# A change to a kernel

A Trainium2 kernel in Tile. Each change is traced through the code before it is run; then its result is given, and at the end why.

## The inputs

From the reference program:

~~~python
D_MODEL = 2048
BATCH = 1
SEQ = 256
DEPTH = 2
N_MIXERS = 2
CHUNK = 128
GMLP_EXPAND = 2
GMLP_WIDTH = GMLP_EXPAND * D_MODEL
GMLP_GROUPS = 16
GMLP_GROUP_DIM = GMLP_WIDTH // GMLP_GROUPS
SB_HEAD_DIM = 128
SB_HEADS = D_MODEL // SB_HEAD_DIM
SB_WIDTH = SB_HEADS * SB_HEAD_DIM
Q_BLOCK = 128
N_A = (DEPTH + 1) // 2
N_B = DEPTH // 2
EPS = 1e-6
kernel_name = "hybrid_gmlp_stickbreaking_trunk"
_drawn_inputs = setup_inputs
def setup_inputs(seed: int = 0) -> dict:
    key = jax.random.key(seed)
    ks = jax.random.split(key, 12)
    f32 = jnp.float32
    x = jax.random.normal(ks[0], (BATCH, SEQ, D_MODEL), f32)
    norm_g = 1.0 + 0.02 * jax.random.normal(ks[1], (DEPTH, D_MODEL), f32)
    a_w_in = jax.random.normal(ks[2], (N_A, D_MODEL, 3 * GMLP_WIDTH), f32) * D_MODEL ** -0.5
    a_v_norm_g = 1.0 + 0.02 * jax.random.normal(ks[3], (N_A, GMLP_WIDTH), f32)
    a_w_s = jax.random.normal(ks[4], (N_A, GMLP_GROUPS, CHUNK, CHUNK), f32) * (0.5 * CHUNK ** -0.5)
    a_b_s = 1.0 + 0.1 * jax.random.normal(ks[5], (N_A, GMLP_GROUPS, CHUNK), f32)
    a_w_out = jax.random.normal(ks[6], (N_A, GMLP_WIDTH, D_MODEL), f32) * GMLP_WIDTH ** -0.5
    b_w_in = jax.random.normal(ks[7], (N_B, D_MODEL, 4 * SB_WIDTH), f32) * D_MODEL ** -0.5
    b_w_out = jax.random.normal(ks[8], (N_B, SB_WIDTH, D_MODEL), f32) * SB_WIDTH ** -0.5
    final_g = 1.0 + 0.02 * jax.random.normal(ks[9], (D_MODEL,), f32)
    return {"x": x, "norm_g": norm_g, "a_w_in": a_w_in, "a_v_norm_g": a_v_norm_g,
            "a_w_s": a_w_s, "a_b_s": a_b_s, "a_w_out": a_w_out,
            "b_w_in": b_w_in, "b_w_out": b_w_out, "final_g": final_g}
def setup_inputs(seed=0):
    import zlib
    import numpy as np
    out = dict(_drawn_inputs(seed))
    spreads = {}
    factors = {'norm_g': 3.383, 'a_v_norm_g': 8.0, 'final_g': 2.786}
    for name, (base, spread) in spreads.items():
        noise = np.random.default_rng([zlib.crc32(name.encode()), seed]).standard_normal(out[name].shape)
        drawn = base * np.exp(spread * noise) if base else spread * noise
        out[name] = __import__('jax').numpy.asarray(drawn.astype(out[name].dtype))
    for name, factor in factors.items():
        out[name] = (out[name] * factor).astype(out[name].dtype)
    return out
~~~

## The kernel

This version passes the check below. Parts that the changes do not touch are left out, as marked.

~~~python
from contextlib import ExitStack
import concourse.bass as bass
import concourse.tile as tile
from concourse import mybir
from concourse.masks import make_identity
from concourse._compat import with_exitstack
F32 = mybir.dt.float32
F32R = mybir.dt.float32r
BF16 = mybir.dt.bfloat16
AF = mybir.ActivationFunctionType
ALU = mybir.AluOpType
# ... lines 12 to 19 stand in the diff
    nc = tc.nc
    PSUM = bass.MemoryType.PSUM
    NT, D = x.shape[1], x.shape[2]
    S = NT * P
    W = a_w_out.shape[0]
    G = wst.shape[1]
    GD = W // G
    H = D // P
    KD = D // P
    NC = D // CB
    NV = W // CB
    TPB = CB // P
    GPB = CB // GD
    QS = float(P) ** -0.5
    const = ctx.enter_context(tc.tile_pool(name="const", bufs=1))
    big = ctx.enter_context(tc.tile_pool(name="big", bufs=1))
    wraw = ctx.enter_context(tc.tile_pool(name="wraw", bufs=3))
    wspl = ctx.enter_context(tc.tile_pool(name="wspl", bufs=5))
    sraw = ctx.enter_context(tc.tile_pool(name="sraw", bufs=1))
    jk = ctx.enter_context(tc.tile_pool(name="jk", bufs=2))
    ps_acc = ctx.enter_context(tc.tile_pool(name="ps_acc", bufs=5, space=PSUM))
    ps_ms = ctx.enter_context(tc.tile_pool(name="ps_ms", bufs=3, space=PSUM))
    ident = const.tile([P, P], F32, name="ident")
    make_identity(nc, ident)
    half = const.tile([P, NT], F32, name="half")
    nc.vector.memset(half, -0.5)
    tbl = const.tile([P, NT], F32, name="tbl")
    nc.scalar.activation(tbl, half, AF.Gelu_apprx_tanh)
    warm = jk.tile([P, CB], BF16, tag="junk", name="warm")
    nc.vector.memset(warm, 0.0)
    for i in range(WARM):
        wps = ps_acc.tile([P, CB], F32, tag="acc", name=f"wps{i}")
        nc.tensor.matmul(wps, warm[:, 0:P], warm, start=True, stop=True)
    NG = 2 * KD
    cols = const.tile([P, NG + G], F32, name="cols")
    nc.scalar.dma_start(cols, gcols)
    ssq = const.tile([P, NT, 3, NV], F32, name="ssq")
    es = const.tile([P, CB], F32, name="es")
    def f(ap):
        return ap.bitcast(F32)
    def rstd(idx, nparts, n, name):
        tot = const.tile([P, NT], F32, name=f"{name}_tot")
        nc.vector.tensor_reduce(tot, ssq[:, :, idx, 0:nparts], axis=mybir.AxisListType.X, op=ALU.add)
        ms = const.tile([P, NT], F32, name=f"{name}_ms")
        nc.vector.tensor_scalar(ms, tot, 1.0 / n, EPS, op0=ALU.mult, op1=ALU.add)
        r = const.tile([P, NT], F32, name=f"{name}_r")
        nc.gpsimd.tensor_tensor(r, ms, half, op=ALU.pow)
        return r
    def squares(h, c, layer, n):
        for t in range(NT):
            junk = jk.tile([P, CB], BF16, tag="junk", name=f"junk{layer}_{c}_{t}")
            nc.scalar.activation(junk[:, 0:n], h[:, t, c * CB:c * CB + n], AF.Square,
                                 accum_out=ssq[:, t, layer, c:c + 1])
    def cut(raw, n, name):
        hi = wspl.tile([P, 2, CB], F32R, tag="hi", name=f"{name}_hi")
        nc.scalar.copy(hi[:, 0:n], raw[:, 0:n])
        lo = wspl.tile([P, 2, CB], F32R, tag="lo", name=f"{name}_lo")
        nc.vector.tensor_sub(lo[:, 0:n], raw[:, 0:n], f(hi[:, 0:n]))
        return hi, lo
    def terms(acc, lh, ll, hi, lo, first, last):
        nc.tensor.matmul(acc, lh, hi, start=first, stop=False, skip_group_check=True)
        nc.tensor.matmul(acc, lh, lo, start=False, stop=False, skip_group_check=True)
        nc.tensor.matmul(acc, ll, hi, start=False, stop=last, skip_group_check=True)
    class Left:
        def __init__(self, hi, lo):
            self.hi, self.lo, self.s, self.ks = hi, lo, None, 0
        def part(self, k, t):
            sl = slice(t * P, (t + 1) * P)
            return self.hi[:, k, sl], self.lo[:, k, sl]
        def sums(self, ks, out, name):
# ... lines 90 to 101 stand in the diff
            nc.vector.tensor_sub(s2, s1, a11)
            nc.vector.tensor_sub(s4, a12, s2)
            for i, si in enumerate((s1, s2, s3, s4)):
                nc.scalar.copy(out[:, 0, i], si)
                nc.vector.tensor_sub(out[:, 1, i], si, f(out[:, 0, i]))
# ... lines 107 to 125 stand in the diff
            for g, (k0, n) in enumerate(self.groups):
                hi, lo = cut(b[g], n, f"{self.name}_{nm}{g}")
                for kk in range(n):
# ... lines 129 to 134 stand in the diff
                nc.vector.tensor_sub(into[g], b0[g], b1[g])
        def head(self):
            left = self.left
            self.b11, self.b12 = self.load(0, 0), self.load(0, 1)
            self.b22, self.b21 = self.load(1, 1), self.load(1, 0)
            self.a = self.bank("a")
            yield from self.block(self.b11, lambda k: left.part(k, 0), self.a, "p1", True)
            self.minus(self.b11, self.b12, self.b11)
            self.e = self.bank("e")
# ... lines 144 to 150 stand in the diff
                    pass
            a, e = self.a, self.e
            b = self.bank("b")
            nc.scalar.copy(b, a)
            es = jk.tile([P, CB], F32, tag="es", bufs=1, name=f"{self.name}_es")
            nc.scalar.copy(es, e)
            block(b11, lambda k: left.sum_part(1, k), b, "p6")
            c = self.bank("c")
            nc.scalar.copy(c, b)
            self.minus(b12, b22, b12)
            block(b21, lambda k: left.part(off + k, 0), a, "p2")
            nc.vector.tensor_add(b, b, es)
            block(b12, lambda k: left.sum_part(2, k), c, "p7")
            d = self.bank("d")
            nc.scalar.copy(d, c)
            self.minus(b11, b21, b11)
            block(b22, lambda k: left.sum_part(3, k), b, "p3")
            block(b11, lambda k: left.part(off + k, 1), d, "p4")
            nc.vector.tensor_add(c, c, es)
            self.banks = ((a, d), (b, c))
            if self.mid is not None:
                self.mid()
            for _ in self.column(0):
# ... lines 174 to 190 stand in the diff
        tail = pending.pop() if pending else iter(())
        for _ in pair.head():
            next(tail, None)
        flush(tail)
        pair.body()
        pending.append(pair.column(1))
# ... lines 197 to 206 stand in the diff
            nc.sync.dma_start(raw, src(k0, m))
            hi = wspl.tile([P, m, n], F32R, tag="hi", name=f"{name}_{k0}_hi")
            nc.scalar.copy(hi, raw)
            lo = wspl.tile([P, m, n], F32R, tag="lo", name=f"{name}_{k0}_lo")
            nc.vector.tensor_sub(lo, raw, f(hi))
# ... lines 212 to 218 stand in the diff
        def src(k0, n, j):
            n0 = (c0, c1)[j]
            return w3[:, k0:k0 + n, n0:n0 + CB]
        return src
    def block_of(w, n0, n):
        w3 = w.rearrange("(k p) n -> p k n", p=P)
        return lambda k0, m: w3[:, k0:k0 + m, n0:n0 + n]
    def transposed(pt, get):
        for j in range(2):
            for t in range(NT):
                nc.tensor.transpose(pt[:, j, t * P:(t + 1) * P], get(j, t), ident)
    def home(tag, shape, dtype, name):
        return big.tile(shape, dtype, tag=tag, name=name)
    x_hi = home("x_hi", [P, KD, S], F32R, "x0_hi")
    x_lo = home("x_lo", [P, KD, S], F32R, "x0_lo")
# ... lines 234 to 291 stand in the diff
        mixed = {}
        rv = None
        def mixing(b):
            vg = pa.tile([P, CB], F32, tag="vg", name=f"vg{b}")
            nc.gpsimd.dma_start(vg, a_v_norm_g[0:1, b * CB:(b + 1) * CB].to_broadcast([P, CB]))
            ws = pb.tile([P, GPB, P], F32, tag="ws", name=f"ws{b}")
            nc.gpsimd.dma_start(ws, wst[:, b * GPB:(b + 1) * GPB, :])
            nc.gpsimd.affine_select(ws, ws, pattern=[[0, GPB], [1, P]], compare_op=ALU.is_ge, fill=0.0,
                                    base=0, channel_multiplier=-1)
            wh = pb.tile([P, GPB, P], F32R, tag="wh", name=f"wh{b}")
            wl = pb.tile([P, GPB, P], F32R, tag="wl", name=f"wl{b}")
            nc.scalar.copy(wh, ws)
            nc.vector.tensor_sub(wl, ws, f(wh))
            mixed[b] = []
            for t in range(NT):
                vh = pb.tile([P, CB], F32R, tag="vh", name=f"vh{b}_{t}")
                vl = pb.tile([P, CB], F32R, tag="vl", name=f"vl{b}_{t}")
                vs = v[:, t, b * CB:(b + 1) * CB]
                nc.scalar.activation(vh, vs, AF.Identity, scale=rv[:, t:t + 1])
                nc.vector.scalar_tensor_tensor(vl, vs, rv[:, t:t + 1], f(vh), op0=ALU.mult, op1=ALU.subtract)
                mp = ps_ms.tile([P, CB], F32, tag="ms", name=f"mix{b}_{t}")
                for j in range(GPB):
                    o = mp[:, j * GD:(j + 1) * GD]
                    sl = slice(j * GD, (j + 1) * GD)
                    nc.tensor.matmul(o, wh[:, j, :], vh[:, sl], start=True, stop=False)
                    nc.tensor.matmul(o, wh[:, j, :], vl[:, sl], start=False, stop=False)
                    nc.tensor.matmul(o, wl[:, j, :], vh[:, sl], start=False, stop=True)
                ym = pa.tile([P, CB], F32, tag=f"ym{t}", bufs=2, name=f"ym{b}_{t}")
                nc.vector.tensor_mul(ym, mp, vg)
                mixed[b].append(ym)
# ... lines 322 to 328 stand in the diff
                    sl = slice(i * GD, (i + 1) * GD)
                    nc.vector.scalar_tensor_tensor(ym[:, sl], ym[:, sl], cols[:, NG + g:NG + g + 1], sg[:, sl],
                                                   op0=ALU.add, op1=ALU.mult)
            else:
                y = v[:, t, b * CB:(b + 1) * CB]
                nc.scalar.activation(y, bank, AF.Gelu_apprx_tanh, scale=r1[:, t:t + 1])
                nc.vector.tensor_mul(y, y, ym)
        def mid_gu(b):
            nonlocal rv
            if rv is None:
# ... lines 339 to 347 stand in the diff
    with ExitStack() as lo_:
        po = lo_.enter_context(tc.tile_pool(name="po", bufs=1))
        h = po.tile([P, NT, D], F32, name="h")
        nc.sync.dma_start(h, x)
# ... lines 352 to 358 stand in the diff
            transposed(pt, lambda j, t: h[:, t, (k2 * 2 + j) * P:(k2 * 2 + j + 1) * P])
            for j in range(2):
                k = k2 * 2 + j
                g = cols[:, KD + k:KD + k + 1]
# ... lines 363 to 390 stand in the diff
            squares(h, c, 2, CB)
# ... lines 392 to 413 stand in the diff
    keep = pd.tile([P, 2, P], F32, name="keep")
    nc.vector.memset(keep, 1.0)
    def causal(ap):
        nc.gpsimd.affine_select(ap, ap, pattern=[[0, 2], [1, P]], compare_op=ALU.is_gt, fill=0.0,
                                base=0, channel_multiplier=-1)
    causal(keep)
    parts = {}
# ... lines 421 to 442 stand in the diff
            vh = pd.tile([P, CB], F32R, tag="vh", bufs=2, name=f"bvh{hg}")
            vl = pd.tile([P, CB], F32R, tag="vl", bufs=2, name=f"bvl{hg}")
            nc.scalar.activation(vh, bank, AF.Identity, scale=r2[:, 0:1])
            nc.vector.scalar_tensor_tensor(vl, bank, r2[:, 0:1], f(vh), op0=ALU.mult, op1=ALU.subtract)
            parts["v", hg] = None, vh, vl
        else:
            vf = pd.tile([P, CB], F32, tag="vf", bufs=2, name=f"bvf{hg}")
            nc.scalar.activation(vf, bank, AF.Identity, scale=r2[:, 1:2])
            parts["v", hg] = (vf,) + parts["v", hg][1:]
    SA = 2 * S
    SB = 2 * P
    def attention(hg, pr):
        n = f"{hg}_{pr}"
        qf, qh, ql = parts["q", hg]
        kf, kh, kl = parts["k", hg]
        vf, vh, vl = parts["v", hg]
        A = ps_ms.tile([P, 2, S], F32, tag="ms", name=f"zA{n}")
        Bt = ps_ms.tile([P, 2, P], F32, tag="ms", name=f"zB{n}")
        for j in range(2):
            e = pr * 2 + j
            nc.tensor.matmul(A[:, j, :], kh[:, e, 0:P], qh[:, e, :], start=(j == 0), stop=False,
                             skip_group_check=True)
            nc.tensor.matmul(A[:, j, :], kh[:, e, 0:P], ql[:, e, :], start=False, stop=False,
                             skip_group_check=True)
            nc.tensor.matmul(A[:, j, :], kl[:, e, 0:P], qh[:, e, :], start=False, stop=True,
                             skip_group_check=True)
            nc.tensor.matmul(Bt[:, j, :], kf[:, e, :], qf[:, e, :], start=(j == 0), stop=True,
                             skip_group_check=True)
        az = pd.tile([P, SA + SB], F32, tag="az", name=f"az{n}")
        nc.scalar.activation(az[:, 0:SA], A.rearrange("p j t -> p (j t)"), AF.Abs)
        nc.scalar.activation(az[:, SA:], Bt.rearrange("p j t -> p (j t)"), AF.Abs)
        nc.scalar.activation(az, az, AF.Exp, scale=-1.0)
        nc.scalar.activation(az, az, AF.Ln, bias=1.0)
        sp = az
        spA = sp[:, 0:SA].rearrange("p (j t) -> p j t", j=2)
        spB = sp[:, SA:].rearrange("p (j t) -> p j t", j=2)
        nc.vector.scalar_tensor_tensor(sp[:, 0:SA], A.rearrange("p j t -> p (j t)"), 0.0, az[:, 0:SA],
                                       op0=ALU.max, op1=ALU.add)
        nc.vector.scalar_tensor_tensor(sp[:, SA:], Bt.rearrange("p j t -> p (j t)"), 0.0, az[:, SA:],
                                       op0=ALU.max, op1=ALU.add)
        nc.vector.tensor_mul(spA[:, :, 0:P], spA[:, :, 0:P], keep)
        nc.vector.tensor_mul(spB, spB, keep)
        sh = pd.tile([P, SA + SB], F32R, tag="sh", name=f"sh{n}")
# ... lines 486 to 491 stand in the diff
            nc.tensor.matmul(A[:, :, P:S], mones, part[:, SA:], start=False, stop=True,
# ... lines 493 to 509 stand in the diff
            cs = slice(e * P, (e + 1) * P)
            nc.tensor.matmul(O[:, j, :], vh[:, cs], ah[:, j, :], start=(j == 0), stop=False,
                             skip_group_check=True)
            nc.tensor.matmul(O[:, j, :], vl[:, cs], ah[:, j, :], start=False, stop=False,
                             skip_group_check=True)
            nc.tensor.matmul(O[:, j, :], vh[:, cs], al[:, j, :], start=False, stop=False,
                             skip_group_check=True)
            nc.tensor.matmul(O[:, j, P:S], vf[:, cs], aB[:, j, :], start=False, stop=True,
# ... lines 518 to 531 stand in the diff
    run(qk_pair(1, lambda: heads(0)))
    run(qk_pair(2, lambda: heads(1)))
    run(v_pair(2))
# ... lines 535 to 564 stand in the diff
    yl = Left(y_hi, y_lo)
    h = home("v", [P, NT, D], F32, "h2")
    nc.sync.dma_start(h, hs)
    CH = CB // 2
    blocks = [(c * CB, CB) for c in range(NC - 1)] + [(D - CB, CH), (D - CH, CH)]
    sqf = const.tile([P, NT, len(blocks)], F32, name="sqf")
    def finish(i, t, acc):
        n0, n = blocks[i]
        hs = h[:, t, n0:n0 + n]
        nc.vector.tensor_add(hs, acc, hs)
        junk = pe.tile([P, CB], BF16, tag="junk", bufs=2, name=f"junkf{i}_{t}")
        nc.scalar.activation(junk[:, 0:n], hs, AF.Square, accum_out=sqf[:, t, i:i + 1])
        nc.vector.tensor_mul(hs, hs, gf[:, n0:n0 + n])
    def store(t):
        tot = const.tile([P, 1], F32, name=f"nf_tot{t}")
        nc.vector.tensor_reduce(tot, sqf[:, t, :], axis=mybir.AxisListType.X, op=ALU.add)
        ms = const.tile([P, 1], F32, name=f"nf_ms{t}")
        nc.vector.tensor_scalar(ms, tot, 1.0 / D, EPS, op0=ALU.mult, op1=ALU.add)
        r = const.tile([P, 1], F32, name=f"nf_r{t}")
        nc.gpsimd.tensor_tensor(r, ms, half[:, 0:1], op=ALU.pow)
        for c in range(NC):
            sl = slice(c * CB, (c + 1) * CB)
            if c == 1:
                nc.scalar.activation(h[:, t, sl], h[:, t, sl], AF.Identity, scale=r)
            else:
# ... lines 590 to 596 stand in the diff
    m = 2 * CB // n
    last = []
    for k0 in range(0, H, m):
        raw = wraw.tile([P, m, n], F32, tag="raw", name=f"f{i}_{k0}_raw")
        nc.sync.dma_start(raw, block_of(b_w_out, n0, n)(k0, m))
        hi = wspl.tile([P, m, n], F32R, tag="hi", name=f"f{i}_{k0}_hi")
        nc.scalar.copy(hi, raw)
        lo = wspl.tile([P, m, n], F32R, tag="lo", name=f"f{i}_{k0}_lo")
        nc.vector.tensor_sub(lo, raw, f(hi))
        last.append((hi, lo))
    for t in range(NT):
        acc = ps_acc.tile([P, CB], F32, tag="acc", name=f"f{i}_acc{t}")
        for k in range(H):
            hi, lo = last[k // m]
            lh, ll = yl.part(k, t)
            terms(acc[:, 0:n], lh, ll, hi[:, k % m, :], lo[:, k % m, :], k == 0, k == H - 1)
        finish(i, t, acc[:, 0:n])
        store(t)
TCKW = {"schedule_with_timeline_sim": True}
_OUT = ((P, 2, 2048), "float32")
def kernel(x, norm_g, a_w_in, a_v_norm_g, a_w_s, a_b_s, a_w_out, b_w_in, b_w_out, final_g):
    import numpy as np
    import concourse.bacc as bacc
    from concourse.bass_utils import run_bass_kernel_spmd
    x, norm_g, a_w_s, a_b_s = (np.asarray(a) for a in (x, norm_g, a_w_s, a_b_s))
    d = x.shape[2]
    laid = {
        "x": x[0].reshape(2, P, d).transpose(1, 0, 2),
        "xt": x[0].T.reshape(d // P, P, 2 * P).transpose(1, 0, 2),
        "gcols": np.concatenate([norm_g.reshape(-1, P), a_b_s[0]]).T,
        "wst": a_w_s[0].transpose(2, 0, 1),
        "a_w_in": a_w_in[0], "a_v_norm_g": a_v_norm_g, "a_w_out": a_w_out[0],
        "b_w_in": b_w_in[0], "b_w_out": b_w_out[0], "final_g": final_g,
# ... lines 630 to 632 left out
    for name, a in laid.items():
        a = np.ascontiguousarray(a)
        arrays[f"in_{name}"] = a
        args.append(nc.dram_tensor(f"in_{name}", a.shape, mybir.dt.from_np(a.dtype), kind="ExternalInput").ap())
    args.append(nc.dram_tensor("out_0", _OUT[0], mybir.dt.from_np(np.dtype(_OUT[1])), kind="ExternalOutput").ap())
# ... lines 638 to 641 left out
~~~

## The check

Each version is built for the chip and then run in the instruction-level simulator with its race detector on. The run must end, and the outputs must be finite and agree with the reference within bounds. A version can fail by a data race, a semaphore race, a deadlock, NaN or inf, wrong values, a read of memory that it has not written, or a refusal by the build. The simulator fills memory that was never written with NaN and refuses most reads of bytes that still belong to an earlier tile. Tile gives a tile its slot at its first write; tiles of one tag take their slots in the order in which the code first writes them, while other ready work may be reordered; a deadlock over slots is found when the kernel is built.

## Change 1, to the kernel above

~~~diff
--- before.py
+++ after.py
@@ -12,8 +12,10 @@
 P = 128
 EPS = 1e-6
 CB = 512
-WARM = 10
-KS = 3
+WARM = 13
+KS_A = 4
+KS_GU = 3
+KS_B = 4
 @with_exitstack
 def trunk_kernel(ctx: ExitStack, tc: tile.TileContext, x, xt, gcols, wst, a_w_in, a_v_norm_g,
                  a_w_out, b_w_in, b_w_out, final_g, out):
@@ -90,12 +92,12 @@
             full = []
             for i in range(2):
                 sl = slice(i * ks, (i + 1) * ks)
-                fl = sraw.tile([P, 4, S], F32, tag=f"b1{i + 1}_0", name=f"{name}_full{i}")
+                fl = sraw.tile([P, 4, S], F32, tag=f"b1{i + 1}_1", name=f"{name}_full{i}")
                 nc.vector.tensor_add(fl[:, 0:ks], f(self.hi[:, sl, :]), f(self.lo[:, sl, :]))
                 full.append(fl)
             a11, a12 = full[0][:, 0:ks, 0:P], full[1][:, 0:ks, 0:P]
             a21, a22 = full[0][:, 0:ks, P:S], full[1][:, 0:ks, P:S]
-            sm = [sraw.tile([P, 2, 4, P], F32, tag=f"b2{i + 1}_0", name=f"{name}_sm{i}") for i in range(2)]
+            sm = [sraw.tile([P, 2, 4, P], F32, tag=f"b2{i + 1}_1", name=f"{name}_sm{i}") for i in range(2)]
             s1, s2, s3, s4 = sm[0][:, 0, 0:ks], sm[0][:, 1, 0:ks], sm[1][:, 0, 0:ks], sm[1][:, 1, 0:ks]
             nc.vector.tensor_add(s1, a21, a22)
             nc.vector.tensor_sub(s3, a11, a21)
@@ -107,19 +109,28 @@
             self.s, self.ks = out, ks
         def sum_part(self, i, k):
             return self.s[:, 0, i, k, :], self.s[:, 1, i, k, :]
+    later = []
+    def after(n, work):
+        later.append([n, work])
+    def tick():
+        for entry in list(later):
+            entry[0] -= 1
+            if entry[0] <= 0:
+                later.remove(entry)
+                entry[1]()
     class Pair:
-        def __init__(self, src, left, nk, name, evac, mid=None):
-            self.src, self.left, self.name, self.ks = src, left, name, left.ks
+        def __init__(self, src, left, nk, name, ks, evac, mid=None):
+            self.src, self.left, self.name, self.ks = src, left, name, ks
             self.evac, self.mid = evac, mid
-            self.rest = range(2 * left.ks, nk)
-            self.groups = [(k, min(2, left.ks - k)) for k in range(0, left.ks, 2)]
+            self.rest = [k for k in range(nk) if k >= 2 * left.ks or k % left.ks >= ks]
+            self.groups = [(k, min(2, ks - k)) for k in range(0, ks, 2)]
         def bank(self, nm):
             return ps_acc.tile([P, CB], F32, tag="acc", name=f"{self.name}_{nm}")
         def load(self, i, j):
             tiles = []
             for g, (k, n) in enumerate(self.groups):
                 raw = sraw.tile([P, n, CB], F32, tag=f"b{i + 1}{j + 1}_{g}", name=f"{self.name}_b{i}{j}_{g}")
-                nc.sync.dma_start(raw, self.src(i * self.ks + k, n, j))
+                nc.sync.dma_start(raw, self.src(i * self.left.ks + k, n, j))
                 tiles.append(raw)
             return tiles
         def block(self, b, part, acc, nm, first=False):
@@ -129,6 +140,7 @@
                     k = k0 + kk
                     lh, ll = part(k)
                     terms(acc, lh, ll, hi[:, kk, :], lo[:, kk, :], first and k == 0, k == self.ks - 1)
+                tick()
                 yield
         def minus(self, into, b0, b1):
             for g in range(len(self.groups)):
@@ -144,7 +156,7 @@
             yield from self.block(self.b11, lambda k: left.sum_part(0, k), self.e, "p5", True)
             self.minus(self.b11, self.b22, self.b11)
         def body(self):
-            left, off = self.left, self.ks
+            left, off = self.left, self.left.ks
             b11, b12, b22, b21 = self.b11, self.b12, self.b22, self.b21
             def block(*args):
                 for _ in self.block(*args):
@@ -174,17 +186,23 @@
                 pass
         def column(self, j):
             left, banks = self.left, self.banks[j]
-            for k0 in self.rest[::2]:
-                raw = wraw.tile([P, 2, CB], F32, tag="raw", name=f"{self.name}_{j}{k0}_raw")
-                nc.sync.dma_start(raw, self.src(k0, 2, j))
-                hi, lo = cut(raw, 2, f"{self.name}_{j}{k0}")
+            for i in range(0, len(self.rest), 2):
+                ks = self.rest[i:i + 2]
+                raw = wraw.tile([P, 2, CB], F32, tag="raw", name=f"{self.name}_{j}{ks[0]}_raw")
+                if ks[1] == ks[0] + 1:
+                    nc.sync.dma_start(raw, self.src(ks[0], 2, j))
+                else:
+                    for kk in range(2):
+                        nc.sync.dma_start(raw[:, kk:kk + 1], self.src(ks[kk], 1, j))
+                hi, lo = cut(raw, 2, f"{self.name}_{j}{ks[0]}")
                 for kk in range(2):
                     for t in range(NT):
-                        lh, ll = left.part(k0 + kk, t)
-                        terms(banks[t], lh, ll, hi[:, kk, :], lo[:, kk, :], False, k0 + kk == self.rest[-1])
-                if k0 + 1 == self.rest[-1]:
+                        lh, ll = left.part(ks[kk], t)
+                        terms(banks[t], lh, ll, hi[:, kk, :], lo[:, kk, :], False, ks[kk] == self.rest[-1])
+                if ks[1] == self.rest[-1]:
                     for t in range(NT):
                         self.evac(j, t, banks[t])
+                tick()
                 yield
     pending = []
     def run(pair):
@@ -197,10 +215,10 @@
     def flush(tail=None):
         for _ in tail if tail is not None else (pending.pop() if pending else ()):
             pass
-    def product(src, left, nk, name, n=CB, before=None):
+    def product(src, left, ks, name, n=CB, before=None):
         banks = [ps_acc.tile([P, CB], F32, tag="acc", name=f"{name}_acc{t}") for t in range(NT)]
         m = 2 * CB // n
-        for k0 in range(0, nk, m):
+        for k0 in ks[::m]:
             if before is not None:
                 before(k0)
             raw = wraw.tile([P, m, n], F32, tag="raw", name=f"{name}_{k0}_raw")
@@ -212,7 +230,9 @@
             for kk in range(m):
                 for t in range(NT):
                     lh, ll = left.part(k0 + kk, t)
-                    terms(banks[t][:, 0:n], lh, ll, hi[:, kk, :], lo[:, kk, :], k0 + kk == 0, k0 + kk == nk - 1)
+                    terms(banks[t][:, 0:n], lh, ll, hi[:, kk, :], lo[:, kk, :],
+                          k0 + kk == ks[0], k0 + kk == ks[-1])
+            tick()
         return [b[:, 0:n] for b in banks]
     def columns(w, c0, c1):
         w3 = w.rearrange("(k p) n -> p k n", p=P)
@@ -234,58 +254,70 @@
     left = Left(x_hi, x_lo)
     v = home("v", [P, NT, W], F32, "v")
     XC = 4
+    raws = ("b11_0", "b12_0", "b22_0", "b21_0")
+    w4 = a_w_in.rearrange("(k p) (c n) -> p k c n", p=P, n=CB)
+    xr = []
     def first(k):
-        if k % XC:
-            return
-        xr = wraw.tile([P, XC, S], F32, tag="raw", name=f"xr{k}")
-        nc.sync.dma_start(xr, xt[:, k:k + XC, :])
-        for i in range(XC):
-            g = cols[:, k + i:k + i + 1]
-            nc.scalar.activation(x_hi[:, k + i, :], xr[:, i, :], AF.Identity, scale=g)
-            nc.vector.scalar_tensor_tensor(x_lo[:, k + i, :], xr[:, i, :], g, f(x_hi[:, k + i, :]),
-                                           op0=ALU.mult, op1=ALU.subtract)
-    with ExitStack() as lv:
-        pv = lv.enter_context(tc.tile_pool(name="pv", bufs=1))
-        banks = [[ps_acc.tile([P, CB], F32, tag="acc", name=f"v0_acc{t}{j}") for t in range(NT)] for j in range(2)]
-        w4 = a_w_in.rearrange("(k p) (c n) -> p k c n", p=P, n=CB)
-        for k in range(KD):
-            first(k)
-            raw = wraw.tile([P, 2, CB], F32, tag="raw", name=f"v0_{k}_raw")
-            nc.sync.dma_start(raw, w4[:, k, NV:NV + 2, :])
-            hi, lo = cut(raw, 2, f"v0_{k}")
-            for j in range(2):
-                for t in range(NT):
-                    lh, ll = left.part(k, t)
-                    terms(banks[j][t], lh, ll, hi[:, j, :], lo[:, j, :], k == 0, k == KD - 1)
-        h = pv.tile([P, NT, D], F32, name="h0")
-        nc.sync.dma_start(h, x)
-        for c in range(NC):
-            squares(h, c, 0, CB)
-        r1 = rstd(0, NC, D, "n0")
-        left.sums(KS, home("xs", [P, 2, 4, KS, P], F32R, "xs0"), "s0")
+        if k % XC == 0:
+            xr.append(sraw.tile([P, XC, S], F32, tag=raws[k // XC], name=f"xr{k}"))
+            for i, n in ((0, 1), (1, XC - 1)) if k == 0 else ((0, XC),):
+                nc.sync.dma_start(xr[-1][:, i:i + n, :], xt[:, k + i:k + i + n, :])
+        g = cols[:, k:k + 1]
+        xk = xr[-1][:, k % XC, :]
+        nc.scalar.activation(x_hi[:, k, :], xk, AF.Identity, scale=g)
+        nc.vector.scalar_tensor_tensor(x_lo[:, k, :], xk, g, f(x_hi[:, k, :]), op0=ALU.mult, op1=ALU.subtract)
     def evac_v(b, t, bank):
         vs = v[:, t, b * CB:(b + 1) * CB]
         nc.scalar.activation(vs, bank, AF.Gelu_apprx_tanh, scale=r1[:, t:t + 1])
         junk = jk.tile([P, CB], BF16, tag="junk", name=f"junkv{b}_{t}")
         nc.scalar.activation(junk, vs, AF.Square, accum_out=ssq[:, t, 1, b:b + 1])
-    for j in range(2):
+    banks = [[ps_acc.tile([P, CB], F32, tag="acc", name=f"v0_acc{t}{j}") for t in range(NT)] for j in range(2)]
+    for k in range(KD // 2):
+        raw = wraw.tile([P, 2, CB], F32, tag="raw", name=f"v0_{k}_raw")
+        if k == 0:
+            for j in range(2):
+                nc.sync.dma_start(raw[:, j], w4[:, k, NV + j, :])
+            first(k)
+        else:
+            first(k)
+            nc.sync.dma_start(raw, w4[:, k, NV:NV + 2, :])
+        hi, lo = cut(raw, 2, f"v0_{k}")
+        for j in range(2):
+            for t in range(NT):
+                lh, ll = left.part(k, t)
+                terms(banks[j][t], lh, ll, hi[:, j, :], lo[:, j, :], k == 0, False)
+    for k in range(KD // 2, KD):
+        first(k)
+    left.sums(KS_A, home("xs", [P, 2, 4, KS_A, P], F32R, "xs0"), "s0")
+    for c in range(NC):
+        hc = sraw.tile([P, NT, CB], F32, tag=raws[c], name=f"h0_{c}")
+        nc.sync.dma_start(hc, x[:, :, c * CB:(c + 1) * CB])
         for t in range(NT):
-            evac_v(j, t, banks[j][t])
+            junk = jk.tile([P, CB], BF16, tag="junk", name=f"junk0_{c}_{t}")
+            nc.scalar.activation(junk, hc[:, t, :], AF.Square, accum_out=ssq[:, t, 0, c:c + 1])
+    r1 = rstd(0, NC, D, "n0")
+    def v_pair0(b):
+        p = Pair(columns(a_w_in, W + b * CB, W + (b + 1) * CB), left, KD, f"v{b}", KS_A,
+                 lambda j, t, bank: evac_v(b + j, t, bank))
+        return p
+    p0 = v_pair0(0)
+    p0.banks, p0.rest = banks, list(range(KD // 2, KD))
+    for _ in p0.column(0):
+        pass
+    pending.append(p0.column(1))
     for b in range(2, NV, 2):
-        run(Pair(columns(a_w_in, W + b * CB, W + (b + 1) * CB), left, KD, f"v{b}",
-                 lambda j, t, bank, b=b: evac_v(b + j, t, bank)))
-    NCH = 4
-    KC = W // P // NCH
-    yc = [None] * NCH
-    def make_yT(ci, tile_):
-        yc[ci] = tile_
-        for k2 in range(KC // 2):
-            pt = ps_ms.tile([P, 2, S], F32, tag="ms", name=f"yT{ci}_{k2}")
-            c0 = (ci * KC + k2 * 2) * P
-            transposed(pt, lambda j, t: v[:, t, c0 + j * P:c0 + (j + 1) * P])
-            sl = slice(k2 * 2, k2 * 2 + 2)
-            nc.scalar.copy(tile_[:, 0, sl, :], pt)
-            nc.vector.tensor_sub(tile_[:, 1, sl, :], pt, f(tile_[:, 0, sl, :]))
+        run(v_pair0(b))
+    yc = {}
+    def make_yT(k2, tile_):
+        yc[k2] = tile_
+        pt = ps_ms.tile([P, 2, S], F32, tag="ms", name=f"yT{k2}")
+        transposed(pt, lambda j, t: v[:, t, (k2 * 2 + j) * P:(k2 * 2 + j + 1) * P])
+        nc.scalar.copy(tile_[:, 0], pt)
+        nc.vector.tensor_sub(tile_[:, 1], pt, f(tile_[:, 0]))
+    def make_yTs(k2, tag, name):
+        all_ = home(tag, [P, 4, 2, 2, S], F32R, name)
+        for i in range(4):
+            make_yT(k2 + i, all_[:, i])
     with ExitStack() as lg:
         pa = lg.enter_context(tc.tile_pool(name="pa", bufs=1))
         pb = lg.enter_context(tc.tile_pool(name="pb", bufs=2))
@@ -322,7 +354,7 @@
         def evac_gu(b, j, t, bank):
             ym = mixed[b][t]
             if j == 0:
-                sg = pa.tile([P, CB], F32, tag=f"sg{t}", name=f"sg{b}_{t}")
+                sg = jk.tile([P, CB], F32, tag=f"sg{t}", name=f"sg{b}_{t}")
                 nc.scalar.activation(sg, bank, AF.Silu, scale=r1[:, t:t + 1])
                 for i in range(GPB):
                     g = b * GPB + i
@@ -339,9 +371,9 @@
                 rv = rstd(1, NV, W, "nv")
             mixing(b)
             if b == NV - 1:
-                make_yT(0, home("xs", [P, 2, KC, S], F32R, "yc0"))
+                make_yTs(0, "xs", "yc0")
         for b in range(NV):
-            run(Pair(columns(a_w_in, 2 * W + b * CB, b * CB), left, KD, f"gu{b}",
+            run(Pair(columns(a_w_in, 2 * W + b * CB, b * CB), left, KD, f"gu{b}", KS_GU,
                      lambda j, t, bank, b=b: evac_gu(b, j, t, bank), mid=lambda b=b: mid_gu(b)))
         flush()
     hs = ctx.enter_context(tc.tile_pool(name="hs", bufs=1, space=bass.MemoryType.DRAM)).tile([P, NT, D], F32, name="hs")
@@ -352,7 +384,7 @@
         class YLeft:
             def part(self, k, t):
                 sl = slice(t * P, (t + 1) * P)
-                return yc[k // KC][:, 0, k % KC, sl], yc[k // KC][:, 1, k % KC, sl]
+                return yc[k // 2][:, 0, k % 2, sl], yc[k // 2][:, 1, k % 2, sl]
         x1 = None
         def make_hT(k2):
             pt = ps_ms.tile([P, 2, S], F32, tag="ms", name=f"hT{k2}")
@@ -363,28 +395,30 @@
                 nc.scalar.activation(x1[:, 0, k, :], pt[:, j, :], AF.Identity, scale=g)
                 nc.vector.scalar_tensor_tensor(x1[:, 1, k, :], pt[:, j, :], g, f(x1[:, 0, k, :]),
                                                op0=ALU.mult, op1=ALU.subtract)
-        s1 = None
         def beside(c, k0):
-            nonlocal x1, s1
+            nonlocal x1
             if c == 0:
                 if k0 == 2:
-                    make_yT(1, home("x_hi", [P, 2, KC, S], F32R, "yc1"))
+                    make_yTs(4, "x_hi", "yc1")
                 elif k0 == 8:
-                    make_yT(2, home("x_lo", [P, 2, KC, S], F32R, "yc2"))
+                    make_yTs(8, "x_lo", "yc2")
                 elif k0 == 16:
-                    make_yT(3, po.tile([P, 2, KC, S], F32R, name="yc3"))
+                    for i in range(4):
+                        make_yT(12 + i, sraw.tile([P, 2, 2, S], F32R, tag=raws[i], name=f"yc3{i}"))
             elif k0 == 8:
                 if c == 1:
                     x1 = home("v", [P, 2, KD, S], F32R, "x1")
                 for k2 in range((c - 1) * TPB // 2, c * TPB // 2):
                     make_hT(k2)
-            elif k0 == 20 and c == 2:
-                s1 = po.tile([P, 2, 4, KS, P], F32R, name="xs1_")
+            if c == NC - 1 and k0 == W // P - 8:
                 left1.hi, left1.lo = x1[:, 0], x1[:, 1]
-                left1.sums(KS, s1, "s1")
+                left1.sums(KS_B, home("xs", [P, 2, 4, KS_B, P], F32R, "xs1"), "s1")
         left1 = Left(None, None)
         for c in range(NC):
-            acc = product(block_of(a_w_out, c * CB, CB), YLeft(), W // P, f"o{c}", before=lambda k0: beside(c, k0))
+            ks = list(range(W // P))
+            if c == NC - 1:
+                ks = ks[:8] + ks[-8:] + ks[8:-8]
+            acc = product(block_of(a_w_out, c * CB, CB), YLeft(), ks, f"o{c}", before=lambda k0: beside(c, k0))
             for t in range(NT):
                 hb = h[:, t, c * CB:(c + 1) * CB]
                 nc.vector.tensor_add(hb, acc[t], hb)
@@ -392,22 +426,18 @@
         for k2 in range((NC - 1) * TPB // 2, NC * TPB // 2):
             make_hT(k2)
         nc.sync.dma_start(hs, h)
-        xs1 = home("xs", [P, 2, 4, KS, P], F32R, "xs1")
-        nc.scalar.copy(xs1[:, 0], f(s1[:, 0]))
-        nc.vector.tensor_copy(xs1[:, 1], f(s1[:, 1]))
-        left1.s = xs1
     r2 = rstd(2, NC, D, "n1")
     r2q = const.tile([P, NT], F32, name="r2q")
     nc.vector.tensor_scalar_mul(r2q, r2, QS)
     yf = home("x_hi", [P, H, S], F32, "yf")
     l1 = ctx.enter_context(ExitStack())
     pd = l1.enter_context(tc.tile_pool(name="pd", bufs=1))
-    scr = pd.tile([P, 2, P], F32, name="scr")
+    scr = pd.tile([P, 2, P], F32, tag="az", name="scr")
     nu = pd.tile([P, P], F32R, name="nu")
     nc.gpsimd.memset(scr, -1.0)
     mones = pd.tile([P, P], F32R, name="mones")
     nc.vector.tensor_copy(mones, scr[:, 0, :])
-    scr2 = pd.tile([P, P], F32, name="scr2")
+    scr2 = pd.tile([P, P], F32, tag="sh", name="scr2")
     nc.gpsimd.affine_select(scr2, scr[:, 0, :], pattern=[[-1, P]], compare_op=ALU.is_ge, fill=0.0,
                             base=0, channel_multiplier=1)
     nc.vector.tensor_copy(nu, scr2)
@@ -421,22 +451,29 @@
     def evac_qk(hg, j, t, bank):
         nm, r = (("q", r2q), ("k", r2))[j]
         if t == 0:
-            parts[nm] = pd.tile([P, NT, CB], F32, tag="qk", bufs=2, name=f"{nm}{hg}")
+            parts[nm] = pd.tile([P, NT, CB], F32, tag="qk", name=f"{nm}{hg}")
             if j == 0:
-                parts["s"] = home("x_lo", [P, 4, TPB, S], F32R, f"qks{hg}")
+                parts["s"] = home("x_lo", [P, 8, TPB, P], F32R, f"qks{hg}")
         sb, sp = parts[nm], parts["s"]
         nc.scalar.activation(sb[:, t, :], bank, AF.Identity, scale=r[:, t:t + 1])
         if t == 0:
             return
-        full = pd.tile([P, TPB, P], F32, tag=f"{nm}f", name=f"{nm}f{hg}")
-        hi, lo = sp[:, 2 * j], sp[:, 2 * j + 1]
-        for k2 in range(TPB // 2):
+        if j == 0:
+            hi, lo = (sp[:, 2 * i:2 * i + 2].rearrange("p a e t -> p (a e t)").rearrange("p (e t) -> p e t", t=S)
+                      for i in range(2))
+        else:
+            hi, lo = sp[:, 4], sp[:, 5]
+        full = f(sp[:, 6 + j])
+        def turn(k2):
             pt = ps_ms.tile([P, 2, S], F32, tag="ms", name=f"{nm}Tp{hg}_{k2}")
             transposed(pt, lambda i, t: sb[:, t, (k2 * 2 + i) * P:(k2 * 2 + i + 1) * P])
             sl = slice(k2 * 2, k2 * 2 + 2)
-            nc.scalar.copy(hi[:, sl, :], pt)
-            nc.vector.tensor_sub(lo[:, sl, :], pt, f(hi[:, sl, :]))
+            n = S if j == 0 else P
+            nc.scalar.copy(hi[:, sl, :], pt[:, :, 0:n])
+            nc.vector.tensor_sub(lo[:, sl, :], pt[:, :, 0:n], f(hi[:, sl, :]))
             nc.vector.tensor_copy(full[:, sl, :], pt[:, :, P:S])
+        for k2 in range(TPB // 2):
+            after(1 + k2, lambda k2=k2: turn(k2))
         parts[nm, hg] = full, hi, lo
     def evac_v1(hg, t, bank):
         if t == 0:
@@ -486,6 +523,7 @@
         sl = pd.tile([P, SA + SB], F32R, tag="sl", name=f"sl{n}")
         nc.scalar.copy(sh, sp)
         nc.vector.tensor_sub(sl, sp, f(sh))
+        yield
         for part in (sh, sl):
             nc.tensor.matmul(A.rearrange("p j t -> p (j t)"), nu, part[:, 0:SA], start=False, stop=True,
                              skip_group_check=True)
@@ -493,17 +531,18 @@
                              skip_group_check=True)
             nc.tensor.matmul(Bt.rearrange("p j t -> p (j t)"), nu, part[:, SA:], start=False, stop=True,
                              skip_group_check=True)
-        a = pd.tile([P, SA + SB], F32, tag="a", name=f"a{n}")
+        a = pd.tile([P, SA + SB], F32, tag="az", name=f"a{n}")
         aA = a[:, 0:SA].rearrange("p (j t) -> p j t", j=2)
         aB = a[:, SA:].rearrange("p (j t) -> p j t", j=2)
         nc.scalar.activation(a[:, 0:SA], A.rearrange("p j t -> p (j t)"), AF.Exp)
         nc.scalar.activation(a[:, SA:], Bt.rearrange("p j t -> p (j t)"), AF.Exp)
         causal(aA[:, :, 0:P])
         causal(aB)
-        ah = pd.tile([P, 2, S], F32R, tag="ah", name=f"ah{n}")
-        al = pd.tile([P, 2, S], F32R, tag="al", name=f"al{n}")
+        ah = pd.tile([P, 2, S], F32R, tag="sh", name=f"ah{n}")
+        al = pd.tile([P, 2, S], F32R, tag="sl", name=f"al{n}")
         nc.scalar.copy(ah, aA)
         nc.vector.tensor_sub(al, aA, f(ah))
+        yield
         O = ps_ms.tile([P, 2, S], F32, tag="ms", name=f"O{n}")
         for j in range(2):
             e = pr * 2 + j
@@ -518,14 +557,23 @@
                              skip_group_check=True)
         e0 = hg * TPB + pr * 2
         nc.vector.tensor_copy(yf[:, e0:e0 + 2, :], O)
-    def heads(hg):
-        for pr in range(TPB // 2):
-            attention(hg, pr)
+    def heads(hg, done=None):
+        def steps():
+            for pr in range(TPB // 2):
+                yield from attention(hg, pr)
+            yield
+            if done is not None:
+                done()
+        it = steps()
+        def go():
+            if next(it, it) is not it:
+                after(3, go)
+        go()
     def qk_pair(hg, mid=None):
-        return Pair(columns(b_w_in, hg * CB, D + hg * CB), left1, KD, f"qk{hg}",
+        return Pair(columns(b_w_in, hg * CB, D + hg * CB), left1, KD, f"qk{hg}", KS_B,
                     lambda j, t, bank: evac_qk(hg, j, t, bank), mid)
     def v_pair(hg):
-        return Pair(columns(b_w_in, 2 * D + hg * CB, 2 * D + (hg + 1) * CB), left1, KD, f"bv{hg}",
+        return Pair(columns(b_w_in, 2 * D + hg * CB, 2 * D + (hg + 1) * CB), left1, KD, f"bv{hg}", KS_B,
                     lambda j, t, bank: evac_v1(hg + j, t, bank))
     run(qk_pair(0))
     run(v_pair(0))
@@ -535,30 +583,37 @@
     run(qk_pair(3, lambda: heads(2)))
     l2 = ctx.enter_context(ExitStack())
     pe = y_hi = y_lo = None
-    gates = {}
-    def mid_g():
+    gates, turns = {}, []
+    def gates_next():
         nonlocal pe, y_hi, y_lo
-        heads(3)
         l1.close()
         pe = l2.enter_context(tc.tile_pool(name="pe", bufs=1))
         y_hi = home("x_lo", [P, H, S], F32R, "y_hi")
         y_lo = pe.tile([P, H, S], F32R, name="y_lo")
+        for i, work in enumerate(turns):
+            after(1 + i, work)
     def evac_g(hg, t, bank):
-        sg = gates[t] = pe.tile([P, CB], F32, tag=f"sg{t}", bufs=2, name=f"bsg{hg}_{t}")
+        sg = gates[t] = jk.tile([P, CB], F32, tag=f"sg{t}", name=f"bsg{hg}_{t}")
         nc.scalar.activation(sg, bank, AF.Silu, scale=r2[:, t:t + 1])
         if t == 0:
             return
-        for k2 in range(TPB // 2):
+        sgs = dict(gates)
+        def turn(k2):
             pt = ps_ms.tile([P, 2, S], F32, tag="ms", name=f"gT{hg}_{k2}")
-            transposed(pt, lambda j, t: gates[t][:, (k2 * 2 + j) * P:(k2 * 2 + j + 1) * P])
+            transposed(pt, lambda j, t: sgs[t][:, (k2 * 2 + j) * P:(k2 * 2 + j + 1) * P])
             e0 = hg * TPB + k2 * 2
             sl = slice(e0, e0 + 2)
             nc.vector.tensor_mul(yf[:, sl, :], pt, yf[:, sl, :])
             nc.scalar.copy(y_hi[:, sl, :], yf[:, sl, :])
             nc.vector.tensor_sub(y_lo[:, sl, :], yf[:, sl, :], f(y_hi[:, sl, :]))
+        for k2 in range(TPB // 2):
+            if pe is None:
+                turns.append(lambda k2=k2: turn(k2))
+            else:
+                after(1 + k2, lambda k2=k2: turn(k2))
     for hg in (0, 2):
-        run(Pair(columns(b_w_in, 3 * D + hg * CB, 3 * D + (hg + 1) * CB), left1, KD, f"bg{hg}",
-                 lambda j, t, bank, hg=hg: evac_g(hg + j, t, bank), None if hg else mid_g))
+        run(Pair(columns(b_w_in, 3 * D + hg * CB, 3 * D + (hg + 1) * CB), left1, KD, f"bg{hg}", KS_B,
+                 lambda j, t, bank, hg=hg: evac_g(hg + j, t, bank), None if hg else (lambda: heads(3, gates_next))))
     flush()
     gf = pe.tile([P, D], F32, name="gf")
     nc.gpsimd.dma_start(gf, final_g.rearrange("(o d) -> o d", o=1).to_broadcast([P, D]))
@@ -590,7 +645,7 @@
                 nc.vector.tensor_scalar_mul(h[:, t, sl], h[:, t, sl], r)
             (nc.sync if c % 2 == 0 else nc.scalar).dma_start(out[:, t, sl], h[:, t, sl])
     for i, (n0, n) in enumerate(blocks[:-1]):
-        acc = product(block_of(b_w_out, n0, n), yl, H, f"f{i}", n)
+        acc = product(block_of(b_w_out, n0, n), yl, range(H), f"f{i}", n)
         for t in range(NT):
             finish(i, t, acc[t])
     i, (n0, n) = len(blocks) - 1, blocks[-1]
~~~

### Trace

1. The diff, hunk by hunk.
 - Constants: `WARM` 13; `KS` splits into `KS_A=4`, `KS_GU=3`, `KS_B=4`.
 - `sums`: scratch moves to tags `b11_1`, `b12_1`, `b21_1`, `b22_1` of `sraw`.
 - `later`/`after`/`tick` are added; `Pair` takes `ks`, builds `rest` as a list, and ticks in `block` and `column`.
 - `column` takes index pairs; `product` takes a list `ks`.
 - Start: `xr` and `h0_c` in `sraw` tags `b.._0`; the second half of `v0` goes through `p0.column`.
 - `make_yT` works on two k at a time; `yc3` goes to `sraw`; `sg` goes to `jk`; the last output block reorders k.
 - `xs1` is written in tag `xs` directly.
 - `scr`, `scr2`, `a`, `ah`, `al` share tags `az`, `sh`, `sl`; `qk` drops to one buffer; `qks` is `[P, 8, TPB, P]` in `x_lo` and includes `full`.
 - Transposes of q, k and gates are deferred by `after`; `attention` becomes a generator driven by `go` every three ticks; `gates_next` closes `pd`.

2. Space, by KiB per partition. `big` 16+16+32+16 = 80; `wraw` 12; `wspl` 40; `sraw` eight tags of 4 = 32; `jk` 2+2+4+4 = 12. Sum 176, plus about 3.5 for `const`. `pd`: az 3, sh 3, sl 3, nu 0.5, mones 0.5, keep 1, qk 4, vh and vl 8, vf 4 = 27. Peak 206.5 KiB. In bytes: 176×1024 = 180224, `const` with each tile rounded up to 32 bytes 3584, `pd` 27648, in all 211456. The older version at `po` held 160+44 KiB plus the same 3584, 212480, and passed. `pa`+`pb` add 24 and `pe` adds 26, both below 27. Space closes.

3. Indices of `Pair`. With `KS_GU=3` and `left.ks=4`, `rest` is [3,7,8,...,15], ten entries. The first pair (3,7) takes two DMAs, the rest are adjacent. The blocks cover 0..2 and 4..6, since `load` uses `i * self.left.ks + k` and `off` is `left.ks`. Every k is used once. With `ks=4`, `rest` is 8..15, four trips. Closed.

4. Start. Is `v0` accumulated once per k? The loop covers k 0..7 with `k == 0` as start and no stop; `p0.rest` is 8..15, `p0.banks[j][t]` matches `banks[j][t]`, and `w4` column `NV` equals column `W`. `xr0..xr12` occupy four tags, and `h0_c` follows each after its reads. `sums` uses only the `_1` tags, after x_hi 0..7 exist. `r1` exists before `evac_v` runs. Closed.

5. Output product. For c=3, `ks` is 0..7, 24..31, 8..23. At `k0 == 24` `sums` writes `xs1` over `yc0`; `yc0` serves k 0..7, whose matmuls precede in code. The `x1` entries 0..7 were made at c=1 and c=2. `yc3` in `b.._0` does not meet the `_1` scratch. `terms` starts on `ks[0]` and stops on `ks[-1]`=23. Closed.

6. Layout of `qks`. q hi takes `sp[:, 0:2]`, q lo `sp[:, 2:4]`, each 2·4·128 = 1024 = 4·256 elements. k hi and lo take 4 and 5 with P columns, and `attention` reads `kh[:, e, 0:P]` only. `full` takes 6 and 7. No overlap.

7. Shared tags in `attention`. `a` follows `az` after `nc.vector.tensor_sub(sl, sp, f(sh))`, the last read of `sp`. `ah` and `al` follow the `part` matmuls on `sh` and `sl`. `scr` is read by `mones` and `scr2` before the first `az`. Closed.

8. Timing of the deferred work. Does `attention(0, ...)` finish with `qks0` before `qks1` is first written? `run(qk_pair(1, lambda: heads(0)))` calls `self.mid()` and then `self.column(0)` in `body`.
 - At mid: `go` runs the first segment of `attention(0,0)`, which writes `A` and `Bt` (two `ms` banks), then `after(3, go)`.
 - Trips (8,9) and (10,11): the counter goes 3→2→1.
 - Trip (12,13): the counter reaches 0; the second segment runs, then `after(3, go)`.
 - Trip (14,15): `self.evac` comes before `tick()`. `evac_qk(1,0,0,...)` does `parts["s"] = home("x_lo", ...)`, and t=1 queues `after(1, turn(0))` and `after(2, turn(1))`. The tick runs `turn(0)`; `go` stands at 2.
 - Next tick: `turn(1)`. Tick after that: the third segment of `attention(0,0)`. Three ticks later: the first segment of `attention(0,1)`.
 So `nc.scalar.copy(hi[:, sl, :], ...)` on `qks1` stands in the code before `attention(0,1)` reads `kh`, `qh`, `ql`, `kl`, `kf`, `qf` of `qks0`.

9. Does an extra slot or a reordering rescue this? `big` has `bufs=1`, so tag `x_lo` has one slot. The release of `qks0` depends on all its accessors, the `attention(0,1)` matmuls included. The first write of `qks1` must wait for them. Other ready work may move ahead, so the question is whether those matmuls can become ready.

10. The `ms` banks in code order, three slots: A00, Bt00, pt0 (`turn(0)` of q1), pt1 (`turn(1)`), O00, A01, Bt01.
 - A00 and Bt00 release after the `Exp` activations; O00 releases after `nc.vector.tensor_copy(yf...)`. None of these needs `qks1`.
 - pt0 is written by transposes, but its readers are the copies into `hi`, `lo`, `full`, all inside `qks1`. It stays held. pt1 likewise.
 - O00 takes the third slot and frees it. A01 takes it. Its release needs the `nu` matmuls on `sh`/`sl`, whose `sp` includes `Abs` of Bt01.
 - Bt01 needs a fourth slot. Held are pt0, pt1 and A01.
 The cycle: Bt01 waits for pt0, pt1 or A01; pt0 and pt1 wait for the `x_lo` slot; that slot waits for `nc.tensor.matmul(Bt[:, j, :], kf[:, e, :], qf[:, e, :], ...)` of `attention(0,1)`; A01 waits for Bt01. Because tiles of a tag are first written in code order, A01 and Bt01 cannot overtake pt0 and pt1.

11. Could a tick fall so that `attention(0,1)` comes earlier? The only ticks between mid and the evacuation are trips 1 to 3, and all four later segments need ticks 3, 6, 9, 12 and on. No `flush` drains `later`. The cycle does not depend on the schedule.

12. Remaining places. `gates_next` runs after the final segment, and early gate turns sit in `turns` while `pe is None`; `sgs = dict(gates)` freezes the tiles. `sg{t}` in `jk` has two buffers. The `qk` tag with one buffer adds to the same jam, since q1 is held until its turns complete. `gates_next` and the gate turns are not reached before the cycle.

13. Weighing. Space, indices and start-up close. The staggered heads leave `qks0` live while `qks1` must be written into the single `x_lo` slot, and the three `ms` banks close the loop. This is certain on every order that keeps tag order, and it should be met as a slot deadlock when the kernel is built, before any value is computed. The forecast is a deadlock.

Verdict before the run: it deadlocks (chance of passing: 6 in 100).

### Result

The version deadlocked.

~~~text
DeadlockException: Deadlock detected!
Tile h2_9232 (needed by I-9233, InstDMACopy from kernel.py::622) is waiting for a slot of tag 'v' of pool 'big' (bufs=1); all of that tag's slots are held by x1_5097.
Tile qks1_7006 (needed by I-7014, InstTensorCopy from kernel.py::472) is waiting for a slot of tag 'x_lo' of pool 'big' (bufs=1); all of that tag's slots are held by qks0_6277.
Tile zB0_1_7081 (needed by I-7085, InstMatmult from kernel.py::506) is waiting for a slot of tag 'ms' of pool 'ps_ms' (bufs=3); all of that tag's slots are held by qTp1_0_7009, qTp1_1_7044, zA0_1_7080.
Tile qk3_b10_1_7897 (needed by I-7898, InstDMACopy from kernel.py::133) is waiting for a slot of tag 'b21_1' of pool 'sraw' (bufs=1); all of that tag's slots are held by bv2_b10_1_7486.
Tile qk3_b01_0_7887 (needed by I-7888, InstDMACopy from kernel.py::133) is waiting for a slot of tag 'b12_0' of pool 'sraw' (bufs=1); all of that tag's slots are held by bv2_b01_0_7476.
Tile qk3_b01_1_7889 (needed by I-7890, InstDMACopy from kernel.py::133) is waiting for a slot of tag 'b12_1' of pool 'sraw' (bufs=1); all of that tag's slots are held by bv2_b01_1_7478.
Tile qk3_b11_0_7891 (needed by I-7892, InstDMACopy from kernel.py::133) is waiting for a slot of tag 'b22_0' of pool 'sraw' (bufs=1); all of that tag's slots are held by bv2_b11_0_7480.
Tile qk3_b11_1_7893 (needed by I-7894, InstDMACopy from kernel.py::133) is waiting for a slot of tag 'b22_1' of pool 'sraw' (bufs=1); all of that tag's slots are held by bv2_b11_1_7482.
Tile qk3_b00_0_7883 (needed by I-7884, InstDMACopy from kernel.py::133) is waiting for a slot of tag 'b11_0' of pool 'sraw' (bufs=1); all of that tag's slots are held by bv2_b00_0_7472.
Tile qk3_b00_1_7885 (needed by I-7886, InstDMACopy from kernel.py::133) is waiting for a slot of tag 'b11_1' of pool 'sraw' (bufs=1); all of that tag's slots are held by bv2_b00_1_7474.
[cut]
~~~

## Trying a fix

Steps 8 to 10 found this loop: `qks1_7006` waits for `qks0_6277`, and `zB0_1_7081` waits behind `qTp1_0_7009`, `qTp1_1_7044` and `zA0_1_7080`. The cut message's other printed entries follow from it. `after(3, go)` sets the late timing; every `heads` call uses it.

~~~diff
--- before.py
+++ after.py
@@ -568,5 +568,5 @@
         def go():
             if next(it, it) is not it:
-                after(3, go)
+                after(1, go)
         go()
     def qk_pair(hg, mid=None):
~~~

Resumptions now fall on ticks 1 to 4 after `mid`. The last read of `qks0`, on tick 2, precedes the first write of `qks1`; on tick 4 `go` stands in `later` before the turns, so all head banks precede the turn banks. `gates_next` runs on tick 5, with the first gate turns already stored. Space is unchanged. The open risk is a second fault hidden so far, in the gate phase or in the values, which have never been computed. Chance of passing: 85 in 100.

The patched version was refused by the build.

~~~text
DOES NOT COMPILE: [INTERNAL_ERROR] [NCC_INLA001] Unhandled exception with message: === BIR verification failed ===
Reason: Instruction output is consumed by FP32r matmult I-6897 but is not rounded to FP32r
Instruction: I-6287
Opcode: TensorCopy
Instruction Source: (TensorCopy: I-6287)Source Kernel "kernel:"File "kernel.py",line 474
Output index: 0
Argument AP:
Access Pattern: [[4096,128],[1,256]]
Offset: 3072
Memory Location: {qks0_6277}@SB<0,36480>(128x16384)#Internal DebugInfo: <qks0_6277||[128, 8, 4, 128]>
[cut]
~~~

### A second try, on top of the first

The slot deadlock is gone; the build now gets past it to a second fault that it hid. The message names TensorCopy I-6287, which writes 256 elements at offset 3072 of `qks0_6277`, and says that FP32r matmult I-6897 consumes them unrounded. A plane of `qks` is TPB × P = 512 elements, so 3072 is plane 6: `nc.vector.tensor_copy(full[:, sl, :], ...)` through `full = f(sp[:, 6 + j])`. The FP32r matmuls shown read only planes 0 to 5, so the build likely matches writers to readers by whole tile; the message is cut. Rounding `full` would cost the accuracy of `Bt`. It needs a plain F32 tile, for q and for k. Two more 2 KiB tiles in `pd` give 215552 bytes, above the 212480 that passed. `sg0` and `sg1` of `jk` already have that size and are idle until the gates.

~~~diff
--- before.py
+++ after.py
@@ -464,5 +464,5 @@
         else:
             hi, lo = sp[:, 4], sp[:, 5]
-        full = f(sp[:, 6 + j])
+        full = jk.tile([P, TPB, P], F32, tag=f"sg{j}", name=f"{nm}f{hg}")
         def turn(k2):
             pt = ps_ms.tile([P, 2, S], F32, tag="ms", name=f"{nm}Tp{hg}_{k2}")
~~~

`qks` then has only F32R writers, and `full` is read only by the F32 matmuls into `Bt`. Space stays at 211456 bytes. Each `sg` tag has two slots: when `bsg0_0` is first written, the third head group's `full` is released and only the fourth's is held, until tick 4 at the latest. The next gates come later. No slot cycle appears. What remains is another build rule behind the cut, or wrong values. Chance of passing: 84 in 100.

The patched version passed the check.

The patched version passes, with both edits in; it was not run on a chip. The first edit cures the slot cycle for the check and keeps the deferral, but gives up the spacing of three ticks between segments of `attention`. The second takes `full` out of the `x_lo` tile, a part of the change; no run tested it without the first. `[P, 8, TPB, P]` still reserves planes 6 and 7, now unused; six would do.

## Why change 1 failed

For the deadlock the rule is the check's own: a tile gets its slot at its first write, and tiles of one tag are first written in code order. Before the change `mid` ran `heads(0)` whole, so every read of its q and k preceded the next pair's turns.

The second fault has its rule in the second message: the output of a TensorCopy that the build counts as consumed by an FP32r matmult must be rounded to FP32r. The message does not print which plane I-6897 reads. By the code the FP32r matmuls read only planes 0 to 5 and the writer fills plane 6, so the build likely ties writer to reader by tile. The second edit, which passed, fits that. Before the change `full` was an F32 tile of its own in `pd`.

On a chip. The build stops while the instructions are being ordered, so no program exists and nothing reaches a chip.

The trace in hindsight. The forecast of a deadlock was right, and steps 8 to 10 decided it.

Step 8 is false in "Three ticks later: the first segment of `attention(0,1)`": no `yield` follows the `yf` copy, so that segment runs in the same resumption as the third segment of `attention(0,0)`, at tick 6. The cycle stands.

Step 11 counts "all four later segments": there are five, carried by four resumptions at ticks 3, 6, 9 and 12.

Step 12 is false in that the `qk` tag "adds to the same jam". Only the transposes read q1, and they had their banks, so q1 can be released without `qks1`. The patched version passes with that single buffer.

Step 2 holds: no run reports a lack of space.

Step 6 is right that the planes do not overlap, but it did not ask whether a plain F32 writer may share a tile with planes that FP32r matmuls read. That was the second fault.

To carry over. When work is split into steps run by tick counters, write out the first writes of each tag in code order, and, for each reader of a single-slot tile that stands after its successor's first write, check that it can still run while the successor waits. It cannot where it needs a PSUM bank that is released only through that successor. When tiles are merged, check the dtype of every writer as well as the offsets.
